# A change to a kernel

A Trainium2 kernel in Tile for eight cores. Each change is traced through the code before it is run; then its result is given, and at the end why.

## The inputs

From the reference program:

~~~python
D_MODEL = 2048
BATCH = 1
SEQ = 1024
DEPTH = 1
D_MIX = D_MODEL
D_BRANCH = D_MIX // 4
RWKV_HEAD = 64
RWKV_HEADS = D_BRANCH // RWKV_HEAD
RWKV_LORA_W = 64
RWKV_LORA_A = 64
RWKV_GN_EPS = 64e-5
ATT_HEAD = 64
ATT_Q_HEADS = D_BRANCH // ATT_HEAD
ATT_KV_HEADS = 2
ATT_GROUP = ATT_Q_HEADS // ATT_KV_HEADS
WINDOW = 128
ATT_BLOCK = WINDOW
NEG_INF = -1e30
POOL_WINDOWS = (2, 4, 8, 16)
POOL_GROUPS = len(POOL_WINDOWS)
POOL_CH = D_BRANCH // POOL_GROUPS
SGU_CHUNK = 128
SGU_GROUPS = 4
SGU_CH = D_BRANCH // SGU_GROUPS
LN_EPS = 1e-5
NORM_EPS = 1e-6
A_COLS = 3 * D_BRANCH + RWKV_LORA_W + RWKV_LORA_A
B_COLS = D_BRANCH + 2 * ATT_KV_HEADS * ATT_HEAD
C_COLS = D_BRANCH
D_COLS = 2 * D_BRANCH
G_COLS = D_MIX
D_IN = A_COLS + B_COLS + C_COLS + D_COLS + G_COLS
SPLITS = (A_COLS, A_COLS + B_COLS, A_COLS + B_COLS + C_COLS, A_COLS + B_COLS + C_COLS + D_COLS)
kernel_name = 'hybrid_parallel_rwkv7_swa_pool_sgu'
_first_inputs = setup_float32
~~~

The reference program's inputs, by name, type and shape, before any split over the cores:

~~~text
x: bfloat16 [1, 1024, 2048]
pre_norm_w: bfloat16 [1, 2048]
post_norm_w: bfloat16 [1, 2048]
w_in: bfloat16 [1, 2048, 6016]
shift_mu: bfloat16 [1, 1664]
rwkv_w0: bfloat16 [1, 512]
rwkv_w_up: bfloat16 [1, 64, 512]
rwkv_a0: bfloat16 [1, 512]
rwkv_a_up: bfloat16 [1, 64, 512]
rwkv_k_k: bfloat16 [1, 512]
rwkv_k_a: bfloat16 [1, 512]
rwkv_r_k: bfloat16 [1, 8, 64]
rwkv_ln_w: bfloat16 [1, 512]
rwkv_ln_b: bfloat16 [1, 512]
attn_sinks: bfloat16 [1, 8]
pool_w: bfloat16 [1, 4, 128, 128]
pool_scale: bfloat16 [1, 512]
sgu_norm_w: bfloat16 [1, 512]
sgu_w: bfloat16 [1, 4, 128, 128]
sgu_b: bfloat16 [1, 4, 128]
w_out: bfloat16 [1, 2048, 2048]
~~~

## The kernel

This version passes the check below. Parts that the changes do not touch are left out, as marked.

~~~python
import numpy as np
import ml_dtypes
import concourse.bass as bass
from concourse import mybir
from concourse.replica_groups import get_dma_mask_from_physical, logical_to_physical_core_id
BF = mybir.dt.bfloat16
F32 = mybir.dt.float32
I32 = mybir.dt.int32
OP = mybir.AluOpType
AF = mybir.ActivationFunctionType
AX = mybir.AxisListType
MUL, ADD, SUB, MAX = OP.mult, OP.add, OP.subtract, OP.max
GROUPS = [list(range(8))]
H = slice(64, 128)
LO = slice(0, 64)
T = 1024
ORDERED = {mybir.EngineType.PE, mybir.EngineType.Pool, mybir.EngineType.SP, mybir.EngineType.DVE, mybir.EngineType.Activation}
CW = float(np.exp(-0.5))
class Clock:
    LAT = 0.1
    def __init__(self):
        self.t = {k: 0.0 for k in "TVAP"}
        self.wr, self.touch, self.table = {}, {}, "exp"
    def reset(self, **t):
        self.t.update(t)
        self.wr.clear()
        self.touch.clear()
    @staticmethod
    def where(ap):
        es = mybir.dt.size(ap.dtype) if hasattr(mybir.dt, "size") else (4 if ap.dtype in (F32, I32) else 2)
        dims = list(ap.ap)
        try:
            st, n = int(dims[0][0]), int(dims[0][1])
            off = int(ap.offset)
            p0, c0 = off // st, off % st
            c1 = c0 + sum((int(m) - 1) * int(q) for q, m in dims[1:]) + 1
            return ap.tensor.name, (p0, p0 + n, c0 * es, c1 * es)
        except (TypeError, ValueError):
            return ap.tensor.name, (0, 128, 0, 1 << 30)
    def ready(self, ap):
        name, (a, b, c, d) = self.where(ap[:] if not isinstance(ap, bass.AP) else ap)
        return max([e for (p, q, r, s_, e) in self.wr.get(name, ()) if p < b and a < q and r < d and c < s_], default=0.0) + self.LAT
    def wrote(self, ap, end):
        name, reg = self.where(ap)
        lst = self.wr.setdefault(name, [])
        lst.append(reg + (end,))
        del lst[:-96]
    def note(self, key, op, a, k):
# ... lines 49 to 58 left out
        elif key == "A":
            cost = n / 1.2 + 0.07
            f = str(k.get("func", ""))
            tab = "gelu" if "elu" in f else "exp" if ("Exp" in f or "Tanh" in f) else self.table
            if tab != self.table:
# ... lines 64 to 77 left out
    def run(self, gens):
        live = [[g, None] for g in gens]
        while live:
            now = self.t["T"]
            best, when = None, 1e7
            for th in live:
                r = th[1]() if th[1] else 0.0
                if r <= now + 0.02:
                    best, when = th, now
                    break
                if r < when:
                    best, when = th, r
            assert best is not None, "no stage can go on"
            self.t["T"] = max(now, when)
# ... lines 92 to 96 left out
    def __init__(self, eng, key, clk):
        self._e, self._k, self._c = eng, key, clk
    def __getattr__(self, op):
        f = getattr(self._e, op)
        def call(*a, **k):
            r = f(*a, **k)
            self._c.note(self._k, op, a, k)
            return r
        return call
def input_shard_spec():
    g4 = ("core_a", "core_b")
    return {
        "w_out": (None, None, "hbm"),
        "post_norm_w": (None, "hbm"),
        "pool_w": (None, g4, None, None),
        "sgu_w": (None, g4, None, None),
        "sgu_b": (None, g4, None),
    }
def _consts():
    s = np.arange(128)[:, None]
    t = np.arange(128)[None, :]
    cols = [(s == t)]
    for l in range(7):
        b = 1 << l
        cols.append((s // (2 * b) == t // (2 * b)) & ((s // b) % 2 == 0) & ((t // b) % 2 == 1))
    cols[1:] = [-c.astype(np.float32) for c in cols[1:]]
    cols += [(s <= t), -(s < t).astype(np.float32), (s <= t)]
    return np.concatenate([np.asarray(c, np.float32) for c in cols], axis=1).astype(ml_dtypes.bfloat16)
def _core_table():
    tab = np.zeros((8, 128, 32), np.float32)
    for c in range(8):
        w = 2 << (c // 2)
        tab[c, :, 0] = 1.0 / w
        tab[c, :, 1:17] = w / np.minimum(np.arange(16) + 1, w)
        tab[c, :, 17 + 2 * (c // 2)] = 1.0
        tab[c, :, 18 + 2 * (c // 2)] = 1.0
    return tab
def _bias_table():
    qi = np.arange(128)[:, None]
    sj = np.arange(256)[None, :]
    dist = qi + 128 - sj
    ok = (dist >= 0) & (dist < 128)
    tab = np.zeros((8, 128, 3, 256), ml_dtypes.bfloat16)
    for h in range(8):
        slope = np.float32(2.0 ** (-8.0 * (h + 1) / 8))
        b = np.where(ok, -8 * slope * dist.astype(np.float32), np.float32(-1e30))
        b0 = np.where(ok & (sj >= 128), b, np.float32(-1e30))
        tab[h, :, 0], tab[h, :, 1], tab[h, :, 2] = b0, b, b
    return tab.reshape(8, 128, 768)
def kernel(tc, ins, outs):
    nc = tc.nc
    clk = Clock()
    V, S, P, PE = Eng(nc.vector, "V", clk), Eng(nc.scalar, "A", clk), Eng(nc.gpsimd, "P", clk), Eng(nc.tensor, "T", clk)
    SY = nc.sync
    out = outs[0]
    act = S.activation
    ctab_d = nc.inline_tensor(_core_table(), name="core_tab")
    btab_d = nc.inline_tensor(_bias_table(), name="bias_tab")
# ... lines 155 to 159 left out
    with tc.manual_schedule(engines=ORDERED), pool_ctx as pool, wk_ctx as wk, mm_ctx as pmm, pk_ctx as pwk, \
            nc.allow_non_contiguous_dma(reason="column slices"), nc.allow_low_precision(reason="bf16"):
        def tl(shape, dt=BF, name=None):
            return pool.tile(shape, dt, name=name)
        def wt(shape, dt, tag):
            return wk.tile(shape, dt, name=tag, tag=tag)
        def ps(shape=(128, 512), dt=F32):
            return pwk.tile(list(shape), dt, name="wkp", tag="wkp")
        flags, free, cfg = {}, {}, {"slack": 1.2}
        banks = [pmm.tile([128, 512], F32, name=f"mm{i}") for i in range(4)]
        def on(*aps):
            return lambda: max((clk.ready(a) for a in aps), default=0.0)
        def eng(keys, *aps, slack=None):
            return lambda: max([clk.t[k] - (cfg["slack"] if slack is None else slack) for k in keys] + [clk.ready(a) for a in aps])
        def flag(*names):
            return lambda: max(flags.get(n, 1e8) for n in names)
        def both(*cs):
            return lambda: max(c() for c in cs)
        def mark(name, dt=0.0):
            print('MARK',name,{k:round(v,1) for k,v in clk.t.items()})
            flags[name] = max(clk.t.values()) + dt if dt else 0.0
        def take():
            yield lambda: min(free.values(), default=1e8)
            i = min(free, key=free.get)
            del free[i]
            return i
        def give(i):
            free[i] = clk.touch.get(banks[i][:].tensor.name, 0.0) + clk.LAT
        def bfv(i):
            return banks[i][:].bitcast(BF)
# ... lines 190 to 203 left out
        warm = tl([128, 1], F32, "warm")
        act(out=warm[:], in_=magic[:, 0:1], func=AF.Tanh)
        def wload(dst, col, n):
            SY.dma_start(out=dst, in_=w_in[:, :, bass.ds(pid * 64 + col, n)])
        wlo = arena[:, 6144:8192].rearrange("p (a n) -> p a n", a=16)
        wkv = arena[:, 8192:12288].rearrange("p (a n) -> p a n", a=16)
        wg = {k: tl([128, 16, 128], BF, "wg" + k) for k in ("rk", "qv", "cu", "ba", "cd")}
        wdv = tl([128, 16, 64], BF, "wdv")
        wc = arena[:, 14336:16384].rearrange("p (a n) -> p a n", a=16)
# ... lines 213 to 217 left out
        def hold(dst, src):
            V.tensor_copy(out=dst, in_=src)
        NP = 12
# ... lines 221 to 233 left out
            def pload(col, ap, rows):
                SY.dma_start(out=par_b[rows, col:col + ap.shape[1]], in_=ap)
            def vec(name):
                return ins[name][0, bass.ds(pid * 64, 64)].unsqueeze(1)
# ... lines 238 to 248 left out
        def small_loads_2():
            SY.dma_start(out=par_c[H, 0:1], in_=ins["rwkv_ln_b"][0, bass.ds(pid * 64, 64)].unsqueeze(1))
            SY.dma_start(out=par_c[H, 1:2], in_=ins["sgu_norm_w"][0, bass.ds(pid * 64, 64)].unsqueeze(1))
            SY.dma_start(out=rk2[H, 0:1], in_=ins["rwkv_r_k"][0, bass.ds(pid, 1), :].rearrange("o n -> n o"))
            SY.dma_start(out=cns[:, 128:1408], in_=cns_d[:, 128:1408])
# ... lines 254 to 262 left out
        def param_math():
            V.tensor_copy(out=wup[LO, 1, 0:64], in_=wup[LO, 0, 64:128])
            V.tensor_copy(out=aup[H, 1, 0:64], in_=aup[H, 0, 64:128])
            V.tensor_copy(out=par[:], in_=par_b[:])
            V.tensor_copy(out=par[LO, 0:3], in_=par_b[H, 0:3])
            V.tensor_copy(out=par[LO, 4:8], in_=par_b[H, 4:8])
            V.tensor_scalar(out=hp[:, 0:2], in0=par[:, 4:6], scalar1=0.5, scalar2=None, op0=MUL)
            V.tensor_scalar(out=hp[:, 2:3], in0=par[:, 7:8], scalar1=0.5, scalar2=None, op0=MUL)
            V.tensor_scalar(out=hp[:, 3:4], in0=par[:, 7:8], scalar1=-0.5, scalar2=1.0, op0=MUL, op1=ADD)
            V.tensor_scalar(out=hp[:, 4:8], in0=par[:, 0:4], scalar1=-1.0, scalar2=1.0, op0=MUL, op1=ADD)
        def rsqrt(dst, v, n, tag):
            a = wt([128, n], F32, "rsq_a" + tag)
            V.tensor_scalar(out=a[:].bitcast(I32), in0=v.bitcast(I32), scalar1=1, scalar2=None,
                            op0=OP.arith_shift_right)
            V.tensor_tensor(out=dst.bitcast(I32), in0=magic[:, 0:n], in1=a[:].bitcast(I32), op=SUB)
            for _ in range(2):
                yield eng("V", dst)
                V.tensor_tensor(out=a[:], in0=dst, in1=dst, op=MUL)
                V.scalar_tensor_tensor(out=a[:], in0=a[:], scalar=-0.5, in1=v, op0=MUL, op1=MUL)
                V.scalar_tensor_tensor(out=dst, in0=a[:], scalar=1.5, in1=dst, op0=ADD, op1=MUL)
        def rsqrt1(dst, v):
            a = wt([128, 2], F32, "rsq_1")
            V.tensor_scalar(out=a[:, 0:1].bitcast(I32), in0=v.bitcast(I32), scalar1=1, scalar2=None, op0=OP.arith_shift_right)
            V.tensor_tensor(out=dst.bitcast(I32), in0=magic[:, 0:1], in1=a[:, 0:1].bitcast(I32), op=SUB)
            V.tensor_scalar(out=a[:, 1:2], in0=v, scalar1=-0.5, scalar2=None, op0=MUL)
            for _ in range(2):
                V.tensor_scalar(out=a[:, 0:1], in0=dst, scalar1=a[:, 1:2], scalar2=dst, op0=MUL, op1=MUL)
                V.tensor_scalar(out=dst, in0=a[:, 0:1], scalar1=1.5, scalar2=dst, op0=ADD, op1=MUL)
# ... lines 291 to 306 left out
        junk = arena[:, 4096:5120]
        act(out=junk[:], in_=x_own[:, 0:1024], func=AF.Square, accum_out=ssq[:, 0:1])
        junk2 = arena[:, 5120:6144]
        V.scalar_tensor_tensor(out=junk2[:], in0=x_own[:, 1024:2048], scalar=1.0, in1=x_own[:, 1024:2048],
                               op0=MUL, op1=MUL, accum_out=ssq[:, 1:2])
        ms = tl([128, 1], F32, "ms")
        V.tensor_scalar(out=ms[:], in0=ssq[:, 0:1], scalar1=ssq[:, 1:2], scalar2=2048e-6, op0=ADD, op1=ADD)
# ... lines 314 to 319 left out
        V.tensor_scalar(out=prew[:], in0=prew_b[:], scalar1=float(np.sqrt(2048.0)), scalar2=None, op0=MUL)
        for i in range(4):
# ... lines 322 to 327 left out
            else:
                for a in range(4):
                    act(out=hT[i][:, a, :], in_=pt[:, a, :], func=AF.Copy, scale=prew[:, 4 * i + a:4 * i + a + 1])
        junk_ps = ps()
        for _ in range(9):
            PE.matmul(junk_ps[:], lhsT=ident, rhs=xs[:, 0:512], start=True, stop=True)
        shared = [hq[:], loT[:], kAll[:], vAll[:]] + [st_rx[:]] + [t[:] for t in ba_rx + cd_rx + os_rx]
        with tc.collective(replica_groups=GROUPS, shared_outs=shared, sems=24) as cc:
            sem = list(cc.sems)
            def bcast(dst, src, s, **kw):
                inc = cc.remote_dma_broadcast_einops(dst, src, remote_sem=s, **kw)
                return inc
# ... lines 340 to 345 left out
            def lora():
                plo = ps((128, 128))
                for k in range(16):
                    PE.matmul(plo[:], lhsT=wlo[:, k, :], rhs=hT[k // 4][:, k % 4, :], start=k == 0, stop=k == 15)
                lo_s = tl([128, 128], BF, "lo_s")
                S.copy(out=lo_s[:], in_=plo[:])
                loV = loT[:, 2:2 + T].rearrange("p (r f) -> p r f", r=8)
                i1 = bcast(loV, lo_s[:], sem[4], repeat="R p f -> S p R f")
                cc.wait_inc(sem[4], i1, acquire=[loV])
                hold(wkv[0:1, 0, 0:1], lo_s[0:1, 0:1])
            AR = tl([128, 2, 4, 2, 128], BF, "AR")
# ... lines 357 to 366 left out
            TM = tl([128, 8 * 192 + 64], BF, "TM")
            P.memset(TM[:, 1536:1600], 0.0)
            MT = tl([128, 8 * 64 + 64], BF, "MT")
# ... lines 370 to 372 left out
            QS = tl([128, 1024], BF, "QS")
# ... lines 374 to 380 left out
            def hrhs(k, p):
                return hq[:, 4 * p:4 * p + 4, k // 4, k % 4, :]
            def mmk(acc, w, k, p):
                PE.matmul(acc[:].rearrange("q (b t) -> q b t", b=4), lhsT=w[:, k, :], rhs=hrhs(k, p),
                          start=k == 0, stop=k == 15)
            par_rows = {0: H, 1: LO}
            z1 = tl([128, 3, 512], BF, "z1")
            def evac_z(i, p, src, eng):
                rows = src[1]
                for dst, sc in ((z1[par_rows[p], i, :], hp[rows, 4 + i:5 + i]), (mz[par_rows[p], i, 1:513], par[rows, i:i + 1])):
                    if eng is S:
                        act(out=dst, in_=src[0], func=AF.Copy, scale=sc)
                    else:
                        V.tensor_scalar(out=dst, in0=src[0], scalar1=sc, scalar2=None, op0=MUL)
            a_rk, a_qv = banks[0:2], banks[2:4]
            def first(ws, q):
                for a_, w_, p_ in ws:
                    for k in range(4 * q, 4 * q + 4):
                        mmk(a_, w_, k, p_)
# ... lines 400 to 427 left out
            wload(wdv[:], 3456, 64)
            wload(wg["cd"][:, :, 0:64], 3968 + 1024, 64)
            wload(wg["cd"][:, :, 64:128], 3968 + 1536, 64)
            wcsel = bass.ds((pid // 2) * 128 + 2432, 128)
            SY.dma_start(out=wc[:], in_=w_in[:, :, wcsel])
# ... lines 433 to 436 left out
            wload(wg["cu"][:, :, 64:128], 2944, 64)
            SY.dma_start(out=sk_b[:], in_=ins["attn_sinks"][0, bass.ds(pid, 1)].partition_broadcast(128))
            SY.dma_start(out=ctab[:], in_=ctab_d[bass.ds(pid, 1)].rearrange("o p n -> (o p) n"))
            SY.dma_start(out=lnw_b[:], in_=ins["rwkv_ln_w"][0, bass.ds(pid * 64, 64)].partition_broadcast(128))
            btab = tl([128, 3, 256], BF, "btab")
            SY.dma_start(out=btab[:], in_=btab_d[bass.ds(pid, 1)].rearrange("o p (b n) -> (o p) b n", b=3))
            wload(wg["ba"][:, :, 0:64], 3968 + 512, 64)
            wload(wg["ba"][:, :, 64:128], 3968, 64)
            swr = tl([128, 128], BF, "swr")
            SY.dma_start(out=swr[:], in_=ins["sgu_w"][0, 0])
            sgb = tl([128, 128], BF, "sgb")
            SY.dma_start(out=sgb[H], in_=ins["sgu_b"][0, 0].partition_broadcast(64))
            first(f_qv, 2)
            first(f_rk, 3)
            first(f_qv[:1], 3)
            def composite():
                wcT = arena[:, 4096:6144].rearrange("p (a n) -> p a n", a=16)
                yield eng("V")
                V.scalar_tensor_tensor(out=plw[:], in0=plw[:], scalar=0.5, in1=psb[:], op0=MUL, op1=MUL)
                for i in range(2):
                    bk = yield from take()
                    pt = bfv(bk).rearrange("p (a n) -> p a n", a=8)
                    for a in range(8):
                        PE.transpose(out=pt[:, a, :], in_=wc[:, 8 * i + a, :], identity=ident)
                    if i:
                        wo_load("cd", 1024, 1536)
                    for a in range(0, 8, 4):
                        yield eng("A", pt)
                        S.copy(out=wcT[:, 8 * i + a:8 * i + a + 4, :], in_=pt[:, a:a + 4, :])
                    give(bk)
                for i in range(2):
                    bk = yield from take()
                    yield on(wcT[:, 8 * i:8 * i + 8, :], plw[:])
                    pt = banks[bk][:].rearrange("p (a n) -> p a n", a=8)
                    for a in range(8):
                        PE.matmul(pt[:, a, :], lhsT=wcT[:, 8 * i + a, :], rhs=plw[:], start=True, stop=True)
                    yield eng("A", pt)
                    S.copy(out=wg["cu"][:, 8 * i:8 * i + 8, 0:64], in_=pt[:])
                    give(bk)
                mark("comp")
            def out_params():
                V.tensor_copy(out=rk2[LO, 1:2], in_=rk2[H, 0:1])
                V.tensor_scalar(out=par[:, 8:10], in0=par_c[:], scalar1=0.5, scalar2=None, op0=MUL)
                V.tensor_scalar(out=lnw_b[:], in0=lnw_b[:], scalar1=0.5, scalar2=None, op0=MUL)
            def sgu_setup():
                yield both(flag("AM"), eng("V"))
                V.tensor_scalar(out=sgb[H], in0=sgb[H], scalar1=0.5, scalar2=None, op0=MUL)
                swT = tl([128, 128], BF, "swT")
                bk = yield from take()
                pt = bfv(bk)[:, 0:128]
                PE.transpose(out=pt, in_=swr[:], identity=ident)
                yield eng("V", pt)
                V.tensor_tensor(out=swT[:], in0=pt, in1=cns[:, 8 * 128:9 * 128], op=MUL)
                give(bk)
                rk["swT"] = swT
                mark("swT")
            def lora_shift():
                tlo = arena[:, 0:1024]
                d1 = arena[:, 1024:2048]
                V.tensor_scalar(out=tlo[:], in0=loT[:, 2:2 + T], scalar1=hp[:, 7:8], scalar2=None, op0=MUL)
                V.tensor_scalar(out=d1[:], in0=loT[:, 1:1 + T], scalar1=par[:, 3:4], scalar2=None, op0=MUL)
                V.tensor_tensor(out=tlo[:], in0=tlo[:], in1=d1[:], op=ADD)
                act(out=tlo[LO], in_=tlo[LO], func=AF.Tanh)
                return tlo
            ba_src = [tl([128, 4, 2, 128], BF, f"ba_src{p}") for p in range(2)]
            cd_src = [tl([128, 4, 2, 128], BF, f"cd_src{p}") for p in range(2)]
            yab = [tl([128, 4, 128], BF, f"yab{p}") for p in range(2)]
            sg = {}
            def gate(name, p):
                bk = yield from take()
                a = banks[bk]
                for k in range(16):
                    mmk(a, wg[name], k, p)
                    yield None
                yield eng("A", a[:])
                th = rmask[:].bitcast(BF)[:, 512 * p:512 * p + 512]
                act(out=th[:], in_=a[:], func=AF.Tanh, scale=0.5)
                s = tl([128, 512], BF, f"sg{name}{p}")
                S.copy(out=s[:], in_=a[:])
                give(bk)
                yield eng("V", s[:])
                V.scalar_tensor_tensor(out=s[:], in0=th[:], scalar=1.0, in1=s[:], op0=ADD, op1=MUL)
                sg[name, p] = s
                mark(("sg", name, p))
            def c4(ap):
                return ap.rearrange("p (c t) -> p c t", c=4)
            def dup(src):
                V.tensor_copy(out=src[:, :, 1, :], in_=src[:, :, 0, :])
            def rwkv_pre(tlo):
                px = ps()
                for p in range(2):
                    PE.matmul(px[:], lhsT=wup[:, p, :], rhs=tlo[:, 512 * p:512 * p + 512], start=p == 0, stop=p == 1)
                tw = arena[:, 5632:6656].bitcast(F32)
                act(out=tw[:], in_=px[:], func=AF.Tanh, scale=0.5, bias=hp[:, 0:1])
                px = ps()
                for p in range(2):
                    PE.matmul(px[:], lhsT=aup[:, p, :], rhs=tlo[:, 512 * p:512 * p + 512], start=p == 0, stop=p == 1)
                ta = wt([128, 512], BF, "ta")
                act(out=ta[:], in_=px[:], func=AF.Tanh, scale=0.5, bias=hp[:, 1:2])
                V.tensor_scalar(out=tw[:], in0=tw[:], scalar1=-0.5 * CW, scalar2=-0.5 * CW, op0=MUL, op1=ADD)
                L = arena[:, 3584:4608].bitcast(F32)
                V.tensor_tensor_scan(out=L[:], data0=rmask[:], data1=tw[:], initial=0.0, op0=MUL, op1=ADD)
                Lc = arena[:, 4608:5632].bitcast(F32)
                V.tensor_tensor(out=c4(Lc[:]), in0=c4(L[:]), in1=c4(L[:])[:, :, 63:64].to_broadcast([128, 4, 128]), op=SUB)
                V.tensor_tensor(out=tw[:], in0=Lc[:], in1=tw[:], op=SUB)
                return ta, tw, L, Lc
            def rwkv_exp(ta, tw, L, Lc):
                E, Ei, Em = [arena[:, 2048 + 512 * n:2560 + 512 * n] for n in range(3)]
                act(out=Em[:], in_=tw[:], func=AF.Exp)
                act(out=Ei[:], in_=Lc[:], func=AF.Exp, scale=-1.0)
                act(out=E[:], in_=Lc[:], func=AF.Exp)
                D1 = wt([64, 8], F32, "D1")
                F = wt([64, 8], F32, "F")
                for p in range(2):
                    act(out=D1[:, 4 * p:4 * p + 4], in_=c4(L[par_rows[p]])[:, :, 63], func=AF.Exp)
                    act(out=F[:, 4 * p:4 * p + 4], in_=c4(Lc[par_rows[p]])[:, :, 127], func=AF.Exp)
                return ta, E, Ei, Em, F, D1
            zrows = ((0, a_rk, LO), (1, a_rk, H), (2, a_qv, H))
            def rwkv_z(w_):
                i, a_, rows = zrows[w_]
                for p in range(2):
                    evac_z(i, p, (a_[p][rows], rows), V if i == 1 and p else S)
            def rwkv_zadd(i):
                V.tensor_copy(out=mz[LO, i, 0:1], in_=mz[H, i, 512:513])
                V.tensor_tensor(out=z1[:, i, :], in0=z1[:, i, :], in1=mz[:, i, 0:512], op=ADD)
            def ev_q():
                for p in range(2):
                    S.copy(out=qz[p][LO], in_=a_qv[p][LO])
            def rwkv(pre):
                ta, E, Ei, Em, F, D1 = pre
                rr, kk = z1[:, 0, :], z1[:, 1, :]
                k0 = arena[:, 6656:7168]
                V.tensor_scalar(out=k0[:], in0=kk, scalar1=par[:, 6:7], scalar2=None, op0=MUL)
                SQ = wt([128, 512], BF, "SQ")
                act(out=SQ[:], in_=kk, func=AF.Square, scale=par[:, 6:7])
                ga = arena[:, 7168:7680]
                V.tensor_scalar(out=ga[:], in0=ta[:], scalar1=0.5, scalar2=0.5, op0=MUL, op1=ADD)
                kf = arena[:, 7680:8192]
                V.tensor_scalar(out=kf[:], in0=ta[:], scalar1=hp[:, 2:3], scalar2=hp[:, 3:4], op0=MUL, op1=ADD)
                V.tensor_tensor(out=ga[:], in0=ga[:], in1=k0[:], op=MUL)
                V.tensor_tensor(out=kf[:], in0=kf[:], in1=kk, op=MUL)
                for p in range(2):
                    w_ = par_rows[p]
                    V.tensor_tensor(out=AR[w_, p, :, 0, :], in0=c4(k0[w_]), in1=c4(Em[w_]), op=MUL)
                Bt = wt([128, 512], BF, "Bt")
                V.tensor_tensor(out=Bt[:], in0=ga[:], in1=Ei[:], op=MUL)
                Kt = wt([128, 512], BF, "Kt")
                V.tensor_tensor(out=Kt[:], in0=kf[:], in1=Ei[:], op=MUL)
                P.tensor_tensor(out=AR[LO, 1, :, 1, :], in0=c4(rr[LO]), in1=c4(E[LO]), op=MUL)
                RK = wt([128, 512], BF, "RK")
                P.tensor_tensor(out=RK[:], in0=rr, in1=kf[:], op=MUL)
                V.tensor_tensor(out=AR[H, 0, :, 1, :], in0=c4(rr[H]), in1=c4(E[H]), op=MUL)
                yield lambda: 0.9
                pss = ps((128, 2, 2, 4))
                for c in range(4):
                    PE.matmul(pss[:, 0, :, c], lhsT=SQ[:, 128 * c:128 * c + 128], rhs=oh2[:], start=True, stop=True)
                rss = wt([128, 8], F32, "rss")
                V.tensor_scalar(out=rss[:], in0=pss[:, 0].rearrange("q p c -> q (p c)"), scalar1=1e-24, scalar2=None, op0=MAX)
                V.reciprocal(out=rss[:], in_=rss[:])
                out_params()
                V.tensor_tensor(out=F[:, 0:7], in0=F[:, 0:7], in1=D1[:, 1:8], op=MUL)
                NT = wt([128, 8, 128], BF, "NT")
                AM = wt([128, 8, 384], BF, "AM")
                rk.update(Bt=Bt, Kt=Kt, AM=AM)
                for c in range(8):
# ... lines 602 to 605 left out
                    PE.matmul(pa[:, 256:512], lhsT=Kt[:, cc_], rhs=ar, start=True, stop=True)
                    act(out=NT[:, c, :], in_=pa[:, 0:128], func=AF.Copy, scale=rss[:, c:c + 1])
                    V.tensor_tensor(out=AM[:, c, :], in0=pa[:, 128:512], in1=cns[:, 1024:1408], op=MUL)
                    yield eng("V", slack=0.8)
                    if c == 5:
                        mark("scores")
                def mask(l):
                    return cns[:, 128 * (l + 1):128 * (l + 2)].unsqueeze(1).to_broadcast([128, 8, 128])
                Yf, NL = {}, {}
                def prep(l):
                    if l > 6:
                        return
                    if l:
                        Yf[l] = wk.tile([128, 8, 128], BF, name="Yf", tag="Yf", bufs=3)
                        P.memset(Yf[l][:].rearrange("p c t -> p (c t)").rearrange("p (n h b) -> p n h b", h=2, b=1 << l)[:, :, 1, :], 0.0)
                    NL[l] = wk.tile([128, 8, 128], BF, name="NL", tag="NL", bufs=3)
                    (V if l < 2 else P).tensor_tensor(out=NL[l][:], in0=NT[:], in1=mask(l), op=MUL)
                for l in range(2):
                    prep(l)
                X = wt([128, 8, 128], BF, "X")
                XT = wt([128, 8, 128], BF, "XT")
                mark("AM")
                pss = ps((128, 2, 2, 4))
                for c in range(4):
# ... lines 630 to 646 left out
                    def cols(ap, h):
                        return ap.rearrange("p (n h b) -> p n h b", h=2, b=b)[:, :, h, :]
                    def cols4(t, p, h):
                        return cols(t[:, 4 * p:4 * p + 4, :].rearrange("p c t -> p (c t)"), h)
                    def half_bank(t, o):
                        return t[:, o:o + 256].rearrange("p (n b) -> p n b", b=b)
                    def pcols(t, o, c):
                        return t[:, o + 64 * c:o + 64 * c + 64].rearrange("p (n b) -> p n b", b=b)
# ... lines 655 to 685 left out
                W = wt([128, 8, 128], BF, "W")
                GF = wt([128, 8, 64], BF, "GF")
# ... lines 688 to 716 left out
                for c in range(7):
                    yield on(S_all[:, c, :], MT[LO, 256 * (c // 4):256 * (c // 4) + 256])
                    pst = ps((128, 64))
                    PE.matmul(pst[:], lhsT=ident, rhs=GF[:, c, :], start=True, stop=False)
                    PE.matmul(pst[:], lhsT=MT[:, 64 * c:64 * c + 128], rhs=S_all[:, c, :], start=False, stop=True)
                    act(out=S_all[LO, c + 1, :], in_=pst[LO], func=AF.Copy, scale=F[:, c:c + 1])
                    if c == 2:
                        mark(("S", 0))
                mark(("S", 1))
                cfg["slack"] = 0.8
            rk = {}
            def tokmajor():
                yield flag("AM", "z2")
                Bt, Kt, AM, bon = rk["Bt"], rk["Kt"], rk["AM"], rk["bon"]
                vv = z1[:, 2, :]
                WR = rk["WR"] = wt([128, 8, 128], BF, "WR")
                TMv = TM[:, 0:1536].rearrange("q (p c n) -> q p c n", p=2, c=4)
                tmx = rk["tmx"] = TM[:, 0:1536].rearrange("q (c n) -> q c n", c=8)
                half = {0: slice(64, 128), 1: slice(0, 64)}
                b3 = yield from take()
                pt3 = bfv(b3)[:, 0:512].rearrange("p (c t) -> p c t", c=4)
                for c in range(4):
                    PE.transpose(out=pt3[:, c, :], in_=vv[:, 128 * c:128 * c + 128], identity=ident)
                yield eng("A", pt3)
                for p in range(2):
                    S.copy(out=TMv[:, p, :, 128:192], in_=pt3[:, :, half[p]])
                give(b3)
                b4 = yield from take()
                yield on(TMv[:, :, :, 128:192])
                pav = banks[b4][:].rearrange("p (c n) -> p c n", c=8)
                for c in range(8):
                    PE.matmul(pav[:, c, :], lhsT=AM[:, c, 128:256], rhs=tmx[:, c, 128:192], start=True, stop=True)
                yield eng("A", pav)
                S.copy(out=WR[:, :, 64:128], in_=pav[:])
                give(b4)
                b1 = yield from take()
                pt1 = bfv(b1).rearrange("p (i c t) -> p i c t", i=2, c=4)
                for i, t_ in enumerate((Bt, Kt)):
                    for c in range(4):
                        PE.transpose(out=pt1[:, i, c, :], in_=t_[:, 128 * c:128 * c + 128], identity=ident)
                    yield None
                for p in range(2):
                    yield eng("A", pt1)
                    for i in range(2):
                        S.copy(out=TMv[:, p, :, 64 * i:64 * i + 64], in_=pt1[:, i, :, half[p]])
                give(b1)
                b2 = yield from take()
                pt2 = bfv(b2).rearrange("p (c t) -> p c t", c=8)
                for c in range(8):
                    PE.transpose(out=pt2[:, c, :], in_=AR[:, c // 4, c % 4, 0, :], identity=ident)
                for p in range(2):
                    yield eng("A", pt2)
                    act(out=WR[:, 4 * p:4 * p + 4, 0:64], in_=pt2[:, 4 * p:4 * p + 4, half[p]], func=AF.Copy, scale=-1.0)
                give(b2)
                mark("tok")
                bonv = rk["bonv"] = wt([128, 8, 64], BF, "bonv")
                P.tensor_tensor(out=bonv[:], in0=tmx[:, :, 128:192], in1=bon[:].unsqueeze(2).to_broadcast([128, 8, 64]), op=MUL)
            def rwkv_out(p):
                yield flag("tok", ("S", p))
                W, AM, tmx, bonv = rk["W"], rk["AM"], rk["tmx"], rk["bonv"]
                yield on(S_all[:, 4 * p + 3, :])
                pyy = ps((128, 4, 64))
                for c in range(4):
                    g = 4 * p + c
                    PE.matmul(pyy[:, c, :], lhsT=AM[:, g, 0:128], rhs=W[:, g, 64:128], start=True, stop=False)
                    PE.matmul(pyy[:, c, :], lhsT=AM[:, g, 256:384], rhs=tmx[:, g, 128:192], start=False, stop=False)
                    PE.matmul(pyy[:, c, :], lhsT=QS[:, 128 * g:128 * g + 128], rhs=S_all[:, g, :], start=False, stop=True)
                yv = wt([128, 4, 64], F32, f"yv{p}")
                act(out=yv[:], in_=pyy[:], func=AF.Copy, scale=64.0)
                ysq = wt([128, 4, 64], F32, f"ysq{p}")
                st = wt([128, 3, 4], F32, f"gst{p}")
                act(out=ysq[:], in_=pyy[:], func=AF.Square, scale=8.0)
                V.tensor_reduce(out=st[:, 0, :], in_=pyy[:], axis=AX.X, op=ADD)
                yield eng("V", ysq[:])
                V.tensor_tensor(out=st[:, 2, :], in0=st[:, 0, :], in1=st[:, 0, :], op=MUL)
                V.tensor_reduce(out=st[:, 1, :], in_=ysq[:], axis=AX.X, op=ADD)
                yield eng("V")
                V.tensor_tensor(out=st[:, 1, :], in0=st[:, 1, :], in1=st[:, 2, :], op=SUB)
                V.tensor_scalar(out=st[:, 1, :], in0=st[:, 1, :], scalar1=0.0, scalar2=4096 * 64e-5, op0=MAX, op1=ADD)
                rs = wt([128, 4], F32, f"grs{p}")
                yield from rsqrt(rs[:], st[:, 1, :], 4, str(p))
                ynt = wt([128, 4, 64], BF, f"ynt{p}")
                for c in range(4):
                    V.tensor_scalar(out=ynt[:, c, :], in0=yv[:, c, :], scalar1=st[:, 0, c:c + 1], scalar2=rs[:, c:c + 1], op0=SUB, op1=MUL)
                yield eng("V", ynt[:])
                V.tensor_tensor(out=ynt[:], in0=ynt[:], in1=lnw_b[:].unsqueeze(1).to_broadcast([128, 4, 64]), op=MUL)
                V.tensor_tensor(out=yab[p][:, :, 64:128], in0=ynt[:], in1=bonv[:, 4 * p:4 * p + 4, :], op=ADD)
                yield flag(("att", p), ("sg", "ba", p))
                yield on(yab[p][:])
                pyt = ps((128, 512), BF)[:]
                for c in range(4):
                    PE.transpose(out=pyt[:, 128 * c:128 * c + 128], in_=yab[p][:, c, :], identity=ident)
                V.scalar_tensor_tensor(out=ba_src[p][:, :, 0, :], in0=c4(pyt), scalar=par[:, 8:9], in1=c4(sg["ba", p][:]), op0=ADD, op1=MUL)
                dup(ba_src[p])
                a2a("ba", p, 11 + p)
                mark(("barx", p), 2.5)
            def ba_out(p):
                yield flag(("barx", p), ("att", 0), ("att", 1), "comp", "swT")
                if p:
                    yield flag(("sg", "cd", 1), ("cdrx", 1))
                yield from outp("ba", p)
            def last(p):
                yield flag(("po2", p))
                yield from fin(p)
            def attn(p):
                yield lambda: 5.8
                m = wt([128, 4], F32, f"att_m{p}")
                bks = []
                for i in range(2):
                    bk = yield from take()
                    bks.append(bk)
                    pp = banks[bk][:].rearrange("p (j n) -> p j n", j=2)
                    bb = btab[:, 0:2, :] if (p == 0 and i == 0) else btab[:, 1:3, :]
                    for j in range(2):
                        b = 4 * p + 2 * i + j
                        q = qz[p][:, 128 * (2 * i + j):128 * (2 * i + j) + 128]
                        PE.matmul(pp[:, j, :], lhsT=ident, rhs=bb[:, j, :], start=True, stop=False)
                        if b == 0:
                            PE.matmul(pp[:, j, 0:128], lhsT=q, rhs=kAll[:, 0, :], start=False, stop=False)
                            PE.matmul(pp[:, j, 128:256], lhsT=q, rhs=kAll[:, 0, :], start=False, stop=True)
                        else:
                            PE.matmul(pp[:, j, :].rearrange("p (a t) -> p a t", a=2), lhsT=q, rhs=kAll[:, b - 1:b + 1, :], start=False, stop=True)
                    yield eng("V", pp)
                    V.tensor_reduce(out=m[:, 2 * i:2 * i + 2], in_=pp[:], axis=AX.X, op=MAX)
                nm = wt([128, 4], F32, f"att_nm{p}")
                if p == 0:
                    V.tensor_copy(out=sink[:], in_=sk_b[:])
                    V.tensor_scalar(out=nsink[:], in0=sk_b[:], scalar1=-1.0, scalar2=None, op0=MUL)
                V.tensor_scalar(out=nm[:], in0=m[:], scalar1=-0.125, scalar2=nsink[:], op0=MUL, op1=OP.min)
                sm = wt([128, 4], F32, f"att_sm{p}")
                pe_ = arena[:, 1024 * p:1024 * p + 1024].rearrange("q (b n) -> q b n", b=4)
                for b in range(4):
                    yield eng("A", nm[:])
                    act(out=pe_[:, b, :], in_=banks[bks[b // 2]][:, 256 * (b % 2):256 * (b % 2) + 256], func=AF.Exp, scale=0.125, bias=nm[:, b:b + 1], accum_out=sm[:, b:b + 1])
                    if b % 2:
                        give(bks[b // 2])
                es = wt([128, 4], F32, f"att_es{p}")
                act(out=es[:], in_=nm[:], func=AF.Exp, bias=sink[:])
                mark(("exp", p))
                if p:
                    yield flag(("att", 0))
                bk = yield from take()
                ptp = bfv(bk).rearrange("p (b t) -> p b t", b=8)
                yield on(pe_[:])
                for b in range(4):
                    for j in range(2):
                        PE.transpose(out=ptp[:, 2 * b + j, :], in_=pe_[:, b, 128 * j:128 * j + 128], identity=ident)
                pT = arena[:, 2048:3072].rearrange("q (b n) -> q b n", b=8)
                for h in range(2):
                    yield eng("A", ptp)
                    S.copy(out=pT[:, 4 * h:4 * h + 4, :], in_=ptp[:, 4 * h:4 * h + 4, :])
                give(bk)
                yield eng("V", es[:])
                V.tensor_tensor(out=sm[:], in0=sm[:], in1=es[:], op=ADD)
                V.reciprocal(out=sm[:], in_=sm[:])
                V.tensor_scalar(out=sm[:], in0=sm[:], scalar1=0.5, scalar2=None, op0=MUL)
                bk = yield from take()
                po = banks[bk][:, 0:256].rearrange("p (b n) -> p b n", b=4)
                yield on(pT[:])
                for b in range(4):
                    g = 4 * p + b
                    o = po[:, b, :]
                    if g == 0:
                        PE.matmul(o, lhsT=pT[:, 1, :], rhs=vAll[:, 0:64], start=True, stop=True)
                    else:
                        PE.matmul(o, lhsT=pT[:, 2 * b, :], rhs=vAll[:, 64 * (g - 1):64 * g], start=True, stop=False)
                        PE.matmul(o, lhsT=pT[:, 2 * b + 1, :], rhs=vAll[:, 64 * g:64 * g + 64], start=False, stop=True)
                yield eng("V", po)
                V.tensor_tensor(out=yab[p][:, :, 0:64], in0=po[:], in1=sm[:].unsqueeze(2).to_broadcast([128, 4, 64]), op=MUL)
                give(bk)
                mark(("att", p))
            def dv_proj():
                for g in range(8):
                    for k in range(16):
                        PE.matmul(banks[0][:, 64 * g:64 * g + 64], lhsT=hq[:, g, k // 4, k % 4, :], rhs=wdv[:, k, :], start=k == 0, stop=k == 15)
            def stage_ev():
# ... lines 893 to 899 left out
                rwkv_zadd(2)
                mark("z2")
                yield eng("A")
                S.copy(out=gvb[:], in_=banks[0][:].rearrange("p (g n) -> p g n", g=8))
                give(0)
            def stage_st():
                yield flag(("exp", 0), ("exp", 1))
                yield eng("A")
                act(out=gvb[:], in_=gvb[:], func=AF.Gelu)
                q = wdv[:].rearrange("p a n -> p (a n)").bitcast(F32).rearrange("p (g n) -> p g n", g=8)
                act(out=q[:], in_=gvb[:], func=AF.Square)
                st = tl([128, 16], F32, "dst")
                yield eng("V", gvb[:])
                V.tensor_reduce(out=st[:, 0:8], in_=gvb[:], axis=AX.X, op=ADD)
                yield eng("V", q)
                V.tensor_reduce(out=st[:, 8:16], in_=q, axis=AX.X, op=ADD)
                inc = bcast(st_rx[:], st[:], sem[7], repeat="R p f -> S p R f")
                cc.wait_inc(sem[7], inc, acquire=[st_rx[:]])
                mark("st", 3.0)
                yield flag(("att", 0), ("att", 1))
                late_loads()
                yield flag("st")
                yield eng("V")
                ds = wt([128, 16], F32, "dsum")
                V.tensor_reduce(out=ds[:], in_=st_rx[:].rearrange("p r k -> p k r"), axis=AX.X, op=ADD)
                P.tensor_scalar(out=ds[:], in0=ds[:], scalar1=1.0 / 512, scalar2=None, op0=MUL)
                mq = wt([128, 8], F32, "dmq")
                P.tensor_tensor(out=mq[:], in0=ds[:, 0:8], in1=ds[:, 0:8], op=MUL)
                P.tensor_tensor(out=mq[:], in0=ds[:, 8:16], in1=mq[:], op=SUB)
                P.tensor_scalar(out=mq[:], in0=mq[:], scalar1=0.0, scalar2=1e-5, op0=MAX, op1=ADD)
                rs = wt([128, 8], F32, "drs")
                a_ = wt([128, 16], F32, "rsq_d")
                yield on(mq[:])
                V.tensor_scalar(out=a_[:, 0:8].bitcast(I32), in0=mq[:].bitcast(I32), scalar1=1, scalar2=None, op0=OP.arith_shift_right)
                V.tensor_tensor(out=rs[:].bitcast(I32), in0=magic[:], in1=a_[:, 0:8].bitcast(I32), op=SUB)
                P.tensor_scalar(out=a_[:, 8:16], in0=mq[:], scalar1=-0.5, scalar2=None, op0=MUL)
                for _ in range(2):
                    P.tensor_tensor(out=a_[:, 0:8], in0=rs[:], in1=rs[:], op=MUL)
                    P.tensor_tensor(out=a_[:, 0:8], in0=a_[:, 0:8], in1=a_[:, 8:16], op=MUL)
                    P.tensor_scalar(out=a_[:, 0:8], in0=a_[:, 0:8], scalar1=1.5, scalar2=None, op0=ADD)
                    P.tensor_tensor(out=rs[:], in0=rs[:], in1=a_[:, 0:8], op=MUL)
                yield eng("V", rs[:])
                V.tensor_tensor(out=gvb[:], in0=gvb[:], in1=ds[:, 0:8].unsqueeze(2).to_broadcast([128, 8, 64]), op=SUB)
                yield eng("V")
                V.tensor_tensor(out=vn[:, 64:576].rearrange("p (g n) -> p g n", g=8), in0=gvb[:], in1=rs[:].unsqueeze(2).to_broadcast([128, 8, 64]), op=MUL)
                mark("vn")
            def cu(p):
                yield flag(("exp", 0), ("exp", 1), "comp")
                bk = yield from take()
                a = banks[bk]
                for k in range(16):
                    mmk(a, wg["cu"], k, p)
                    yield None
                gu = wt([128, 512], BF, f"gu{p}")
                yield eng("A", a[:])
                act(out=gu[H], in_=a[H], func=AF.Gelu)
                ca = wt([64, 512], F32, "ca")
                S.copy(out=ca[:], in_=a[LO])
                give(bk)
                cur = slice(16 + 512 * p, 16 + 512 * p + 512)
                if p:
                    yield flag("scan")
                yield eng("V")
                V.tensor_tensor_scan(out=cs[:, cur], data0=ones_b[:], data1=ca[:], initial=cs[:, 15 + 512 * p:16 + 512 * p], op0=MUL, op1=ADD)
                mark("scan")
                yield eng("V")
                d = wt([64, 512], F32, "pd")
                lag = cs[:, bass.ds((16 + 512 * p) - (2 << (pidV // 2)), 512)]
                V.tensor_tensor(out=d[:], in0=cs[:, cur], in1=lag, op=SUB)
                if p == 0:
                    V.tensor_tensor(out=d[:, 0:16], in0=d[:, 0:16], in1=ctab[LO, 1:17], op=MUL)
                yield eng("V")
                V.scalar_tensor_tensor(out=gu[LO], in0=d[:], scalar=ctab[LO, 0:1], in1=ca[:], op0=MUL, op1=SUB)
                cures[p] = gu
                mark(("cu", p))
            def stage_cd():
                for p in range(2):
                    yield flag(("sg", "cd", p), "vn", ("cu", p), "swT")
                    yield from dfin(p, cures[p], rk["swT"])
                    a2a("cd", p, 9 + p)
                    mark(("cdrx", p), 2.3)
            def cd_out(p):
                yield flag(("cdrx", p), ("att", 0), ("att", 1), ("sg", "ba", p), "tok", "comp", "swT")
                yield from outp("cd", p)
            def stage_gate(p):
                if p:
                    yield flag(("att", 1))
                for n_ in ("cd", "ba"):
                    yield from gate(n_, p)
            def dfin(p, gu, swT):
                P.tensor_tensor(out=cd_src[p][:, :, 0, :], in0=c4(gu[:]), in1=c4(sg["cd", p][:]), op=MUL)
                yield on(vn[:])
                pd = ps()
                for b in range(4):
                    PE.matmul(pd[:, 128 * b:128 * b + 128], lhsT=vn[:, 256 * p + 64 * b:256 * p + 64 * b + 128], rhs=swT[:], start=True, stop=True)
                yield eng("V", pd[:])
                yd = wt([128, 512], BF, "jk")
                V.scalar_tensor_tensor(out=c4(yd[H]), in0=c4(pd[H]), scalar=par[H, 9:10],
                                       in1=sgb[H].unsqueeze(1).to_broadcast([64, 4, 128]), op0=MUL, op1=ADD)
                yield eng("V", cd_src[p][:, :, 0, :])
                V.tensor_tensor(out=cd_src[p][H, :, 0, :], in0=c4(yd[H]), in1=cd_src[p][H, :, 0, :], op=MUL)
                dup(cd_src[p])
            def a2a(nm, p, s):
                src = (ba_src if nm == "ba" else cd_src)[p]
                dst = (ba_rx if nm == "ba" else cd_rx)[p]
                inc = bcast(dst[:], src[:].rearrange("p j d t -> p (j d) t"), sem[s], rearrange="R p S f -> S p R f")
                cc.wait_inc(sem[s], inc, acquire=[dst[:]])
            po2, n_po = {}, {}
            def outp(nm, p):
                rx_ = (ba_rx if nm == "ba" else cd_rx)[p]
                if p in po2:
                    yield flag(("po", p))
                else:
                    po2[p], n_po[p] = [], [0, 0]
                    for h in range(2):
                        po2[p].append(banks[(yield from take())])
                    mark(("po", p))
                for r in range(8):
                    for h in range(2):
                        n_po[p][h] += 1
                        PE.matmul(po2[p][h][:], lhsT=rx_[:, r, :], rhs=wo[nm][:, r, 512 * h:512 * h + 512],
                                  start=n_po[p][h] == 1, stop=n_po[p][h] == 16)
                        if n_po[p] == [16, 16]:
                            mark(("po2", p))
                        yield None
            def fin(p):
                os_ = wt([128, 2], F32, f"os{p}")
                zp = wg["cd" if p else "qv"][:].rearrange("p a n -> p (a n)")[:, 1024:2048]
                yield both(on(po2[p][0][:], po2[p][1][:]), flag("o0") if p else on())
                for h in range(2):
                    jk = wt([128, 512], BF, "jk")
                    act(out=jk[:], in_=po2[p][h][:], func=AF.Square, accum_out=os_[:, h:h + 1])
                    V.tensor_tensor(out=zp[:, 512 * h:512 * h + 512], in0=po2[p][h][:], in1=postw[:, 512 * h:512 * h + 512], op=MUL)
                inc = bcast(os_rx[p][:], os_[:], sem[13 + p], repeat="R p f -> S p R f")
                cc.wait_inc(sem[13 + p], inc, acquire=[os_rx[p][:]])
                mark(("os", p), 3.0)
                act(out=sq1[:], in_=eps6[:], func=AF.Sqrt)
                if p:
                    store(0, [slice(512, 1024)], True)
                yield flag(("os", p))
                yield eng("V")
                t = wt([128, 8, 2], F32, "ost")
                V.tensor_tensor(out=t[:], in0=os_rx[p][:], in1=ctab[:, 17:25].unsqueeze(2).to_broadcast([128, 8, 2]), op=MUL)
                v = wt([128, 1], F32, "osv")
                V.tensor_reduce(out=v[:], in_=t[:].rearrange("p r k -> p (r k)"), axis=AX.X, op=ADD)
                r = wt([128, 1], F32, "osr")
                act(out=r[:], in_=v[:], func=AF.Sqrt, scale=1.0 / 2048, bias=eps6[:])
                V.reciprocal(out=r[:], in_=r[:])
                if p == 0:
                    yield flag(("barx", 1))
                cols = [slice(256 * i, 256 * i + 256) for i in range(4)] if p else [slice(0, 512), slice(512, 1024)]
                for c_ in cols:
                    V.scalar_tensor_tensor(out=o_rx[p][:, 0, c_], in0=zp[:, c_], scalar=r[:], in1=xres[p][:, c_], op0=MUL, op1=ADD)
                sems_ = sem[18:22] if p else sem[15:17]
                for arm in tc.SwitchCoreId([mybir.EngineType.Pool], n=128):
                    rank = arm.logical % 8
                    phys = [logical_to_physical_core_id(arm.logical - rank + i, 0) for i in range(8)]
                    masks = [get_dma_mask_from_physical(phys[i], phys[0]) for i in range(8)]
                    for c_, s_ in zip(cols, sems_):
                        if rank == 0:
                            cc.wait_inc(s_, sum(m_.bit_count() for m_ in masks[1:]), acquire=[o_rx[p][:, 1:8, c_]])
# ... lines 1061 to 1065 left out
                else:
                    store(0, cols[:1], False)
                    mark("o0")
            def store(p, cols, held):
                if held:
                    V.tensor_copy(out=o_rx[p][0:1, 0, cols[0].start:cols[0].start + 1], in_=o_rx[p][0:1, 0, cols[0].start:cols[0].start + 1])
                for c_ in cols:
                    with tc.If(pid == 0):
                        for h in range(2):
                            dst = out[0, 512 * p:512 * p + 512, :].rearrange("(j t) (h n) -> t j h n", t=128, h=2)[:, :, h, c_]
                            SY.dma_start(out=dst, in_=o_rx[p][:, :, c_].rearrange("t (j h) n -> t j h n", h=2)[:, :, h])
            wo = {}
            def wo_load(nm, lo, hi):
                wo[nm] = arena[:, (0 if nm == "ba" else 8192):(8192 if nm == "ba" else 16384)].rearrange("p (r n) -> p r n", r=8)
                for hs, base in ((LO, lo), (H, hi)):
                    SY.dma_start(out=wo[nm][hs], in_=ins["w_out"][0, base:base + 512, :].rearrange("(r p) n -> p r n", p=64))
            postw, xres = None, None
            def late_loads():
                nonlocal postw, xres
                postw = wg["qv"][:].rearrange("p a n -> p (a n)")[:, 0:1024]
                SY.dma_start(out=postw[:], in_=ins["post_norm_w"][0].partition_broadcast(128))
                xres = []
                for p in range(2):
                    t = wg["rk"][:].rearrange("p a n -> p (a n)")[:, 1024 * p:1024 * p + 1024]
                    SY.dma_start(out=t[:], in_=ins["x"][0, bass.ds((pid // 2) * 128 + 512 * p, 128),
                                                       bass.ds((pid % 2) * 1024, 1024)])
                    xres.append(t)
                wo_load("ba", 512, 0)
            def drain(g):
                while True:
                    try:
                        next(g)
                    except StopIteration as e:
                        return e.value
# ... lines 1100 to 1119 left out
~~~

## The check

Each version is built for the chip and then run in the instruction-level simulator with its race detector on. The run must end, and the outputs must be finite and agree with the reference within bounds. A version can fail by a data race, a semaphore race, a deadlock, NaN or inf, wrong values, a read of memory that it has not written, or a refusal by the build. The simulator fills memory that was never written with NaN and refuses most reads of bytes that still belong to an earlier tile. Tile gives a tile its slot at its first write; tiles of one tag take their slots in the order in which the code first writes them, while other ready work may be reordered; a deadlock over slots is found when the kernel is built. The race detector takes semaphore waits and drains, with what follows from them, as order. Queue order serves between TensorE's matmuls and transposes, except in the row-tile case below; on another engine it does not order a compute instruction's write after an earlier compute instruction's read, whatever the distance. It also counts as data races, when nothing orders them, two engines on one PSUM bank and 32-partition quadrant, reads included; two matmuls from different row tiles of one tiling mode into one bank and quadrant; and two Pool instructions in which different Q7 cores both read or both write the same 16 partitions, the cores being counted from each operand's start partition. A wait on an engine's compute instruction covers its earlier compute instructions. Most reads of SBUF or PSUM bytes last written under another tensor's name are refused, padding included.

## Change 1, to the kernel above

~~~diff
--- before.py
+++ after.py
@@ -514,8 +514,12 @@
                 s = tl([128, 512], BF, f"sg{name}{p}")
                 S.copy(out=s[:], in_=a[:])
                 give(bk)
-                yield eng("V", s[:])
-                V.scalar_tensor_tensor(out=s[:], in0=th[:], scalar=1.0, in1=s[:], op0=ADD, op1=MUL)
+                if (name, p) == ("cd", 0):
+                    yield eng("V", s[:])
+                    V.scalar_tensor_tensor(out=s[:], in0=th[:], scalar=1.0, in1=s[:], op0=ADD, op1=MUL)
+                else:
+                    yield eng("P", s[:])
+                    P.scalar_tensor_tensor(out=s[:], in0=th[:], scalar=1.0, in1=s[:], op0=ADD, op1=MUL)
                 sg[name, p] = s
                 mark(("sg", name, p))
             def c4(ap):
@@ -796,8 +800,10 @@
                 rs = wt([128, 4], F32, f"grs{p}")
                 yield from rsqrt(rs[:], st[:, 1, :], 4, str(p))
                 ynt = wt([128, 4, 64], BF, f"ynt{p}")
+                V.scalar_tensor_tensor(out=st[:, 0, :], in0=st[:, 0, :], scalar=-1.0, in1=rs[:], op0=MUL, op1=MUL)
+                yield eng("A", st[:])
                 for c in range(4):
-                    V.tensor_scalar(out=ynt[:, c, :], in0=yv[:, c, :], scalar1=st[:, 0, c:c + 1], scalar2=rs[:, c:c + 1], op0=SUB, op1=MUL)
+                    act(out=ynt[:, c, :], in_=yv[:, c, :], func=AF.Identity, scale=rs[:, c:c + 1], bias=st[:, 0, c:c + 1])
                 yield eng("V", ynt[:])
                 V.tensor_tensor(out=ynt[:], in0=ynt[:], in1=lnw_b[:].unsqueeze(1).to_broadcast([128, 4, 64]), op=MUL)
                 V.tensor_tensor(out=yab[p][:, :, 64:128], in0=ynt[:], in1=bonv[:, 4 * p:4 * p + 4, :], op=ADD)
@@ -809,7 +815,7 @@
                 V.scalar_tensor_tensor(out=ba_src[p][:, :, 0, :], in0=c4(pyt), scalar=par[:, 8:9], in1=c4(sg["ba", p][:]), op0=ADD, op1=MUL)
                 dup(ba_src[p])
                 a2a("ba", p, 11 + p)
-                mark(("barx", p), 2.5)
+                mark(("barx", p), 2.5 if p else 4.0)
             def ba_out(p):
                 yield flag(("barx", p), ("att", 0), ("att", 1), "comp", "swT")
                 if p:
@@ -977,7 +983,7 @@
                     yield flag(("sg", "cd", p), "vn", ("cu", p), "swT")
                     yield from dfin(p, cures[p], rk["swT"])
                     a2a("cd", p, 9 + p)
-                    mark(("cdrx", p), 2.3)
+                    mark(("cdrx", p), 2.5 if p else 4.0)
             def cd_out(p):
                 yield flag(("cdrx", p), ("att", 0), ("att", 1), ("sg", "ba", p), "tok", "comp", "swT")
                 yield from outp("cd", p)
~~~

### Trace

**Step 1. Hunks in the diff's order.**
- `gate`: the closing `(th + 1) * s` stays on VectorE for `("cd", 0)` only. For `("ba", 0)`, `("cd", 1)` and `("ba", 1)` it moves to `P.scalar_tensor_tensor`. It touches `th` (a bf16 view of `rmask`) and `sg{name}{p}`, both SBUF.
- `rwkv_out`: one `V.scalar_tensor_tensor` rewrites `st[:, 0, :]` in place. A yield is added, and four `V.tensor_scalar` become four `act(... AF.Identity, scale, bias)` writing `ynt`.
- `mark(("barx", p), ...)`: 4.0 for p = 0, still 2.5 for p = 1.
- `mark(("cdrx", p), ...)`: 4.0 for p = 0, 2.5 instead of 2.3 for p = 1.

No tile, tag, shape or semaphore is added.

**Step 2. Is the Pool operand set legal?** The Trainium skill's GPSIMD page says that engine cannot access PSUM. `s = tl([128, 512], BF, ...)` is a tile of `pool`, and `th = rmask[:].bitcast(BF)[:, 512 * p:512 * p + 512]` is used beside SBUF data by the scan in `rwkv_pre`. The PSUM bank `a` is read only by the two ScalarE instructions ahead, `act(out=th[:], in_=a[:], ...)` and `S.copy(out=s[:], in_=a[:])`, before `give(bk)`. So both tensor inputs and the output are SBUF, bf16, 128 partitions from partition 0, and the scalar is an immediate. The Trainium skill does not list `scalar_tensor_tensor` among Pool operations, nor rule it out. The operation is two ALU steps over two streams, and the kernel already runs `P.tensor_tensor` and `P.tensor_scalar` with these ALU operations. Some doubt remains about the builder; no printed line shows a refusal.

**Step 3. Does the scheduling helper accept key "P"?** `self.t = {k: 0.0 for k in "TVAP"}` holds "P", so `eng("P", s[:])` evaluates `clk.t["P"] - slack`. `Eng(nc.gpsimd, "P", clk)` forwards any method by `getattr`. `note` is partly left out; its handling of this operation on "P" cannot be read. It already receives Pool instructions with `out`, `in0` and `in1`.

**Step 4. Are `th` and `s` ordered across engines?** For p = 0, trip "cd": ScalarE writes `th` at columns 0:512 and `sgcd0`; VectorE reads both. Trip "ba": ScalarE writes `th` at the same columns 0:512, then `sgba0`; Pool reads both. The second `th` write must follow VectorE's read, and the Pool read must follow the ScalarE write. For p = 1 the columns are 512:1024; the "ba" write must follow Pool's read from "cd". These are accesses to named tiles in program order, and Tile draws RAW and WAR edges with semaphores for them. `manual_schedule` fixes order on the engines, and the unchanged ScalarE-to-VectorE handovers rest on the same tracking.

`rmask` is also `data0` of the scan. That read comes in `rwkv_pre`, under the same tensor, so a later `th` write gets a WAR edge on it. The move alters none of this.

**Step 5. Who reads `sg` afterwards, and do the Q7 cores clash?** `sg["cd", 1]` is read by `P.tensor_tensor(out=cd_src[p][:, :, 0, :], in0=c4(gu[:]), in1=c4(sg["cd", p][:]), ...)`. This is Pool after Pool. The Trainium skill warns that consecutive Pool instructions are no barrier between cores. Here writer and reader both start at partition 0 and span 128, so core k touches partitions 16k to 16k+15 in each; no core reads another's bytes. Tile's RAW edge covers completion as well.

`sg["ba", p]` is read by VectorE in `rwkv_out` after `flag(("att", p), ("sg", "ba", p))`. The flag guarantees that the Pool instruction was emitted first, since `mark(("sg", name, p))` follows it. The edge is then cross-engine and gets a wait. In place on `s`, Pool reads and writes the same elements at the same positions, so nothing shifts.

**Step 6. Can Pool's new wait close a cycle?** Pool now waits on ScalarE's copy, which waits on matmuls of bank `a`. Those come earlier in program order. Every engine receives instructions in one emitted order, and each data dependency points backwards in it, so these dependencies alone close no cycle inside a core. Across cores, the broadcasts keep the same emitted order, because the Clock arithmetic does not depend on `pid`. Closed.

**Step 7. Arithmetic of the group norm.** Before: `(yv - st0) * rs`. Now `st0' = (st0 * -1.0) * rs`, and ACTIVATE gives `func(scale * in + bias) = rs * yv - st0 * rs`. The two are equal up to rounding. With sample numbers yv = 10, st0 = 4, rs = 0.5: old 3, new 5 - 2 = 3. The scale of `yv` by 64 and the 8-scaled square are untouched.

**Step 8. Is `st[:, 0, :]` needed with its old sign anywhere later?** Its earlier readers are `V.tensor_tensor(out=st[:, 2, :], in0=st[:, 0, :], in1=st[:, 0, :], op=MUL)` and nothing in `rsqrt`, which takes `st[:, 1, :]`. After the overwrite only the four activations read it. The VectorE WAR against the read that made `st[:, 2, :]` matters, since queue order does not serve there. But the chain `st2` → `st1` by SUB → `rsqrt` → `rs` → the overwrite runs through RAW dependencies that need waits, and a wait on a later instruction covers the earlier one. That closes it.

**Step 9. Operands of the activation.** `rs` is `[128, 4]` F32 and `st` is `[128, 3, 4]` F32, so `rs[:, c:c + 1]` and `st[:, 0, c:c + 1]` are `[128, 1]` pointers. Input is F32 SBUF and output is BF SBUF `[128, 64]`. The ScalarE page takes scale and bias as per-partition pointers applied before the function. Identity is among the cheap functions present in every table set, so it needs no special set. The in-place VectorE result reaches ScalarE through a tracked RAW edge; the four ScalarE writes to `ynt` reach VectorE's multiply by `lnw_b` the same way. Each `ynt` column block is written once, c = 0, 1, 2, 3.

**Step 10. Do the added delays stall the stage runner or starve the banks?** Flags are finite numbers, far below `when = 1e7`, so no assertion follows from 4.0. `outp` takes two banks for each p and no printed line returns them, so bank order matters. The p = 1 pair is taken only after `("cdrx", 1)`, which needs `cu`, `vn` and gate "cd" of p = 1. `cd_out(1)` also needs `("sg", "ba", 1)` and "tok"; `ba_out(1)` needs `("barx", 1)`, which follows `("sg", "ba", 1)`. So every other taker is finished before all four banks are held. With p = 0 holding two, the rest still have two, and both attentions, which hold two at once, are done by `("att", 0), ("att", 1)`.

**Step 11. Slots after reordering.** The shared tag "jk" is used by `dfin` with a yield between write and read, and by `fin` without a later read. The delays for p = 0 push `outp` and `fin(0)` later, away from `dfin(0)`. The depth of `wk` is left out, so an interleaving with `dfin(1)` cannot be excluded or shown. `outp`'s accumulation starts count from `n_po`, so whichever of "cd" and "ba" comes first issues start.

**Step 12. Weighing.** No certain fault was found. The riskiest new access is Pool's in-place read of `th` and `s`, closed by both being SBUF tiles at partition 0 with tracked edges from `S.copy(out=s[:], in_=a[:])`. Residual risks are a refusal of the Pool operation by the builder, or a slot order shifted by timing. The forecast is that the version passes.

Verdict before the run: it passes the check (chance of passing: 82 in 100).

### Result

The version was refused by the build.

~~~text
ValueError: I-1468: Engine Pool is invalid for TensorScalarPtr instruction. Must be DVE. A scalar_tensor_tensor runs only on the Vector engine (DVE), and the compiler refuses the program. Use nc.vector.scalar_tensor_tensor
~~~

## Trying a fix

The build stops with I-1468: a scalar_tensor_tensor, emitted as TensorScalarPtr, is invalid on engine Pool and runs only on DVE. The line that brings it about is the else arm of gate, P.scalar_tensor_tensor(out=s[:], in0=th[:], scalar=1.0, in1=s[:], op0=ADD, op1=MUL), reached for ("ba", 0), ("cd", 1) and ("ba", 1). Its SBUF operands and immediate scalar do not help, because the instruction itself is refused. A repair can compute (th + 1) * s on Pool with instructions that the kernel already issues there. P.tensor_scalar adds 1.0 in place in th, then P.tensor_tensor multiplies by s. Putting the line back on VectorE would undo the move. No other printed P call uses scalar_tensor_tensor.

~~~diff
--- before.py
+++ after.py
@@ -520,5 +520,6 @@
                 else:
                     yield eng("P", s[:])
-                    P.scalar_tensor_tensor(out=s[:], in0=th[:], scalar=1.0, in1=s[:], op0=ADD, op1=MUL)
+                    P.tensor_scalar(out=th[:], in0=th[:], scalar1=1.0, scalar2=None, op0=ADD)
+                    P.tensor_tensor(out=s[:], in0=th[:], in1=s[:], op=MUL)
                 sg[name, p] = s
                 mark(("sg", name, p))
~~~

Both replacements are forms that stage_st and rwkv already run on Pool. They need no new tile; both start at partition 0, and Tile tracks the write to th before its read and before the next gate's write. The sum th + 1 is now rounded to bf16, a small relative error of at most about 1/256. Remaining risks are the Identity activations, which the refusal hid, and an order or slot problem brought by the longer delays. A pass is likely. Chance of passing: 84 in 100.

The patched version passed the check.

The run confirms that the two-instruction form builds and that the rest of the change passes with it; the patched version was not run on a chip. The patch cures the fault for the check. It keeps the product on Pool and the whole change, and gives up the fused form: two Pool instructions, with the sum rounded to bf16 in `th`. The match of the rounded sum was tested only within the check's bounds.

## Why change 1 failed

The rule comes from the build's message: the pairing of opcode and engine decides, whatever the operands' memory, shapes and order. Before the change the fused line stood in `gate` as `V.scalar_tensor_tensor`, on the one engine that the instruction may run on. `P.tensor_scalar` and `P.tensor_tensor` are separate instructions that the kernel already issued on Pool, so the build takes them.

On a chip. The build refuses this version, so no program exists and nothing reaches a chip.

The trace in hindsight. Step 2 went wrong. It tested memory, dtype, start partition and immediate, and then let the line through because "the kernel already runs `P.tensor_tensor` and `P.tensor_scalar` with these ALU operations". That the ALU operations exist on Pool does not show that the fused instruction does.

In the printed code before the change every `scalar_tensor_tensor` is on `V`, in `rsqrt`, `composite`, `cu`, `dfin` and `fin` among others, while the compute calls printed on `P` are `memset`, `tensor_tensor` and `tensor_scalar`. In `stage_st` the Newton steps on Pool are spelled out in `P.tensor_tensor` and `P.tensor_scalar`, where `rsqrt` on VectorE fuses them. That is a hint, not the rule. Step 2 kept some doubt about the builder, and step 12 kept a refusal as a residual risk.

Step 10 said the flags are far below `when = 1e7`; a flag not yet set reads 1e8, above it. The finite marks of 4.0 are small, so its conclusion about them stands.

To carry over. When a change moves an instruction to another engine, check that the engine has that very opcode, not only its operand memories and ALU operations: `scalar_tensor_tensor` is Vector-only, and Pool needs it split.
